# A change to a kernel

A Trainium2 kernel in Tile for eight cores. Each change is traced through the code before it is run; then its result is given, and at the end why.

## The inputs

From the reference program:

~~~python
D_MODEL = 1024
BATCH = 1
SEQ = 1024
DEPTH = 2
N_MIXERS = 2
N_GLA = (DEPTH + 1) // 2
N_DIFF = DEPTH // 2
GLA_HEADS = 4
GLA_DK = D_MODEL // 2
GLA_DV = D_MODEL
GLA_HK = GLA_DK // GLA_HEADS
GLA_HV = GLA_DV // GLA_HEADS
GLA_GATE_RANK = 16
GLA_TAU = 16.0
GLA_CHUNK = 64
DIFF_HEADS = 8
DIFF_HEAD_DIM = D_MODEL // (2 * DIFF_HEADS)
Q_BLOCK = 128
D_FF = -(-8 * D_MODEL // (3 * 256)) * 256
NORM_EPS = 1e-6
SUBLN_EPS = 1e-5
kernel_name = "hybrid_gla_diffattn_swiglu"
_drawn_inputs = setup_float32
def setup_float32(seed: int = 0) -> dict:
    key = jax.random.key(0)
    ks = jax.random.split(key, 20)
    D = D_MODEL
    def w(k, shape, fan_in):
        return jax.random.normal(k, shape, jnp.float32) * fan_in ** -0.5
    def gain(k, shape):
        return 1.0 + 0.02 * jax.random.normal(k, shape, jnp.float32)
    gla_in_w = 2 * GLA_DK + 2 * GLA_DV
    return {
        "x": jax.random.normal(ks[0], (BATCH, SEQ, D), jnp.float32),
        "gla_w_in": w(ks[1], (N_GLA, D, gla_in_w), D),
        "gla_w_gate_a": w(ks[2], (N_GLA, D, GLA_GATE_RANK), D),
        "gla_w_gate_b": w(ks[3], (N_GLA, GLA_GATE_RANK, GLA_DK), GLA_GATE_RANK),
        "gla_b_gate": 0.1 * jax.random.normal(ks[4], (N_GLA, GLA_DK), jnp.float32),
        "gla_norm": gain(ks[5], (N_GLA, GLA_HV)),
        "gla_w_out": w(ks[6], (N_GLA, GLA_DV, D), GLA_DV),
        "diff_w_in": w(ks[7], (N_DIFF, D, 3 * D), D),
        "diff_lam_q1": 0.1 * jax.random.normal(ks[8], (N_DIFF, DIFF_HEAD_DIM), jnp.float32),
        "diff_lam_k1": 0.1 * jax.random.normal(ks[9], (N_DIFF, DIFF_HEAD_DIM), jnp.float32),
        "diff_lam_q2": 0.1 * jax.random.normal(ks[10], (N_DIFF, DIFF_HEAD_DIM), jnp.float32),
        "diff_lam_k2": 0.1 * jax.random.normal(ks[11], (N_DIFF, DIFF_HEAD_DIM), jnp.float32),
        "diff_norm": gain(ks[12], (N_DIFF, 2 * DIFF_HEAD_DIM)),
        "diff_w_out": w(ks[13], (N_DIFF, D, D), D),
        "norm_mixer": gain(ks[14], (DEPTH, D)),
        "norm_ffn": gain(ks[15], (DEPTH, D)),
        "ffn_w_in": w(ks[16], (DEPTH, D, 2 * D_FF), D),
        "ffn_w_out": w(ks[17], (DEPTH, D_FF, D), D_FF),
        "norm_final": gain(ks[18], (D,)),
    }
def setup_float32(seed=0):
    import zlib
    import numpy as np
    out = dict(_drawn_inputs(seed))
    spreads = {}
    factors = {'gla_norm': 3.797,
     'diff_lam_k1': 8.0,
     'diff_lam_q2': 8.0,
     'diff_norm': 6.419,
     'norm_ffn': 2.761,
     'norm_final': 2.902}
    for name, (base, spread) in spreads.items():
        noise = np.random.default_rng([zlib.crc32(name.encode()), seed]).standard_normal(out[name].shape)
        drawn = base * np.exp(spread * noise) if base else spread * noise
        out[name] = __import__('jax').numpy.asarray(drawn.astype(out[name].dtype))
    for name, factor in factors.items():
        out[name] = (out[name] * factor).astype(out[name].dtype)
    return out
def setup_inputs():
    return {k: jnp.asarray(v).astype(jnp.bfloat16) for k, v in setup_float32(0).items()}
~~~

## The kernel

This version passes the check below. Parts that the changes do not touch are left out, as marked.

~~~python
import math
import ml_dtypes
import numpy as np
from concourse import bass, mybir
from concourse.libnrt import ArmIdentity
from concourse.masks import make_identity
from concourse.replica_groups import get_dma_mask_from_physical
BF = mybir.dt.bfloat16
F32 = mybir.dt.float32
ACT = mybir.ActivationFunctionType
ALU = mybir.AluOpType
AX = mybir.AxisListType
GROUPS = [list(range(8))]
LAMBDA_INIT = 0.8 - 0.6 * math.exp(-0.3)
F0 = 256
F1 = 96
def input_shard_spec():
    return {"x": (None, "core_a", None)}
def kernel(tc, ins, outs):
    nc = tc.nc
    out = outs[0]
    pid = nc.sync.partition_id()
    from contextlib import ExitStack
    with ExitStack() as ctx:
# ... lines 25 to 33 left out
        def psum_layout(**bufs):
            pstack.close()
            for nme, n in bufs.items():
                mm[nme] = pstack.enter_context(tc.psum_pool(name=f"ps_{nme}", bufs=n, reuse_waits="tile"))
        def bank(dt=F32, shape=None):
            return mm["bank"].tile(shape or [128, 512], dt, name="bank", tag="bank")
        psum_layout(bank=7)
        wsrc = cpool.tile([128, 512], BF, name="wsrc")
        nc.vector.memset(wsrc[:], 0.5)
        def warm(n):
            ps = bank()
            for i in range(n):
                nc.tensor.matmul(ps[:], lhsT=wsrc[:, 0:128], rhs=wsrc[:], start=(i == 0), stop=(i == n - 1))
# ... lines 47 to 57 left out
        cstb = cpool.tile([128, 512], BF, name="cstb")
        xh = wpool.tile([128, 4, 1024], BF, name="xh")
        xd = ins["x"][0].rearrange("(t p) c -> p t c", p=128)
        xraw = cpool.tile([128, 1024], BF, name="xraw")
        cols = [slice(256 * p, 256 * p + 256) for p in range(4)]
        nc.scalar.dma_start(out=xh[:, :, cols[0]], in_=xd[:, :, cols[0]])
        nc.sync.dma_start(out=xraw[:], in_=ins["x"][0][bass.ds((pid % 4) * 128, 128), :])
        vrow = cpool.tile([16, 128], BF, name="vrow")
        nc.scalar.dma_start(out=vrow[:], in_=ins["norm_mixer"].rearrange("a (k p) -> (a k) p", p=128))
        cst = cpool.tile([128, 128], F32, name="cst")
        ident_f = cst[:, 0:128]
        eyeb = cpool.tile([128, 128], BF, name="eyeb")
# ... lines 70 to 74 left out
        def sync_load(out, in_, gate=None):
            ld = nc.sync.dma_start(out=out, in_=in_)
            if gate is not None:
                tc.add_manual_dep(
                    ld.ins,
                    gate.ins.name,
                    mybir.DependencyInfo(mybir.DependencyClass.Sync, mybir.DependencyReason.DATA),
                    reason="weights queue behind the exchange",
                )
            return ld
        nc.scalar.dma_start(out=xh[:, :, cols[1]], in_=xd[:, :, cols[1]])
        for p in range(2, 4):
            nc.sync.dma_start(out=xh[:, :, cols[p]], in_=xd[:, :, cols[p]])
        NM = 16
        NV = 20
        vrow2 = cpool.tile([NV, 128], BF, name="vrow2")
        half = pid // 4
        head = pid % 4
        gw = ins["gla_w_in"][0].rearrange("(k p) c -> p k c", p=128)
        wga = wpool.tile([128, 8, 16], BF, name="wga")
        nc.scalar.dma_start(out=wga[:], in_=ins["gla_w_gate_a"][0].rearrange("(k p) c -> p k c", p=128))
        wk = wpool.tile([128, 8, 128], BF, name="wk")
        nc.sync.dma_start(out=wk[:], in_=gw[:, :, bass.ds(head * 128 + 512, 128)])
        flag = cpool.tile([128, 2], F32, name="flag")
        nc.sync.dma_start(out=flag[:], in_=flag_d[bass.ds(pid, 1)].rearrange("o p f -> (o p) f"))
        nc.sync.dma_start(out=vrow2[19:20, :], in_=ins["gla_b_gate"][:, bass.ds(head * 128, 128)])
        wb = wpool.tile([16, 128], BF, name="wb")
        nc.sync.dma_start(out=wb[:], in_=ins["gla_w_gate_b"][0][:, bass.ds(head * 128, 128)])
        nc.sync.dma_start(out=vrow2[0:16, :], in_=ins["norm_ffn"].rearrange("a (k p) -> (a k) p", p=128))
        nc.sync.dma_start(out=vrow2[16:17, :], in_=ins["diff_norm"][:, :])
        nc.sync.dma_start(out=vrow2[17:19, :], in_=ins["gla_norm"].rearrange("a (k p) -> (a k) p", p=128))
        wq = wpool.tile([128, 8, 128], BF, name="wq")
        wv = wpool.tile([128, 8, 256], BF, name="wv")
        wr = wpool.tile([128, 8, 256], BF, name="wr")
        wo_gla = wpool.tile([128, 8, 1024], BF, name="wo_gla", tag="womix")
        dw = ins["diff_w_in"][0].rearrange("(k p) c -> p k c", p=128)
        wdq = wpool.tile([128, 8, 128], BF, name="wdq")
        wdk = wpool.tile([128, 8, 128], BF, name="wdk")
        wdv = wpool.tile([128, 8, 128], BF, name="wdv")
        lam_in = cpool.tile([128, 4, 64], BF, name="lam_in")
        gfin = cpool.tile([128, 1024], BF, name="gfin")
        def load_ffn_in(layer, gate):
            w = ins["ffn_w_in"][layer].rearrange("(k p) c -> p k c", p=128)
            w0 = wpool.tile([128, 8, 2, F0], BF, name=f"fin0_{layer}", tag="fin0")
            w1 = wpool.tile([128, 8, 2, F1], BF, name=f"fin1_{layer}", tag="fin1")
            for u in range(2):
                sync_load(w0[:, :, u, :], w[:, :, bass.ds(pid * 352 + u * 2816, F0)], gate)
            for u in range(2):
                sync_load(w1[:, :, u, :], w[:, :, bass.ds(pid * 352 + u * 2816 + F0, F1)], gate)
            return w0, w1
        def load_ffn_out(layer, t, parts, gate):
            w = ins["ffn_w_out"][layer]
            for r in parts:
                if r < 8:
                    sync_load(
                        t[:, 2 * r : 2 * r + 2, :],
                        w[r * 352 : r * 352 + F0, :].rearrange("(t p) c -> p t c", p=128),
                        gate,
                    )
                    continue
                k = r - 8
                p = 0
                while p < 128:
                    flat = k * 128 + p
                    rr, c = divmod(flat, F1)
                    n = min(F1 - c, 128 - p)
                    row = rr * 352 + F0 + c
                    sync_load(t[p : p + n, 16 + k, :], w[row : row + n, :], gate)
                    p += n
        ones_f = cpool.tile([128, 128], F32, name="ones_f")
        nc.vector.memset(ones_f[:], 1.0)
        mhalf = cpool.tile([128, 8], F32, name="mhalf")
        nc.vector.memset(mhalf[:], -0.5)
        vcol = cpool.tile([128, NM + NV], F32, name="vcol")
        vps = bank(BF, shape=[128, NM])
        dnorm = cpool.tile([128, 1], F32, name="dnorm")
        nbg = cpool.tile([128, 1], F32, name="nbg")
        def more_vectors():
            vps = ptp.tile([128, NV], BF, name="vps2", tag="tp")
            nc.tensor.transpose(vps[:], vrow2[:], ident[0:NV, 0:NV])
            return vps
        def spread_vectors(vps):
            nc.vector.tensor_copy(vcol[:, NM : NM + NV], vps[:])
            nc.vector.tensor_scalar(nbg[:], vcol[:, 35:36], -1.0, None, ALU.mult)
            nc.vector.tensor_scalar(dnorm[:], vcol[:, 32:33], 1.0 - LAMBDA_INIT, None, ALU.mult)
        def rsqrt(out_ap, in_ap, n, eps):
            nc.gpsimd.tensor_scalar(out_ap, in_ap, 1.0 / n, eps, ALU.mult, ALU.add)
            nc.gpsimd.tensor_tensor(out_ap, out_ap, mhalf[:, 0 : out_ap.shape[-1]], ALU.pow)
        class Gather:
            pass
        phys = {a.logical: a.pa for a in (ArmIdentity(k, n=128) for k in range(128))}
        class Peers:
            def __init__(self, arm):
                self.arm = arm
                self.rank = arm.logical % 8
                self.base = arm.logical - self.rank
            def engines(self, src, dst):
                return get_dma_mask_from_physical(phys[self.base + src].phys, phys[self.base + dst].phys)
            def send(self, cc, out_ap, in_ap, sem, dst, local=None):
                cc.remote_dma(
                    out_ap,
                    in_ap,
                    remote_sem=sem,
                    local_sem=local,
                    pid=phys[self.base + dst].pnc,
                    routing_id=self.arm.pa.rid,
                    dma_engine_mask=self.engines(self.rank, dst),
                )
            def inc(self, srcs):
                return sum(self.engines(r, self.rank).bit_count() for r in srcs)
            def sent(self, dsts):
                return sum(self.engines(self.rank, r).bit_count() for r in dsts)
            def group(self):
                g = self.rank - self.rank % 4
                return range(g, g + 4)
        def each_core():
            for arm in tc.SwitchCoreId(engines=[mybir.EngineType.Pool], n=128):
                yield Peers(arm)
        def norm_gather(idx, pieces, produce, finish, gcol, with_rows, mid=None, early=None):
# ... lines 194 to 197 left out
            ss = apool.tile([128, np_], F32, name=f"ss{idx}", tag="ss")
            junk = apool.tile([128, 512], BF, name=f"sqj{idx}", tag="sqj")
            xt = apool.tile([128, 8 * 8 * 128], BF, name=f"xt{idx}", tag="xt")
# ... lines 201 to 205 left out
            pay = apool.tile([128, npay], F32, name=f"pay{idx}", tag="pay")
            pall = apool.tile([128, 8, npay], F32, name=f"pall{idx}", tag="pall")
# ... lines 208 to 213 left out
            ) as cc:
                produce(0, 0)
                produce(0, 1)
                for h, (k0, n) in enumerate(zip(starts, pieces)):
# ... lines 218 to 224 left out
                    tp = ptp.tile([128, n, 128], BF, name=f"tp{idx}_{h}", tag="tp")
# ... lines 226 to 230 left out
                    mine = apool.tile([128, n, 128], BF, name=f"mine{idx}_{h}", tag=f"mine{h}")
# ... lines 232 to 246 left out
                g.piece_trigger = cc.last_trigger
                if mid is not None:
                    mid(g)
                tot = apool.tile([128, 1], F32, name=f"tot{idx}", tag="tot")
# ... lines 251 to 253 left out
                if with_rows:
                    diag = apool.tile([128, 128], F32, name=f"diag{idx}", tag="diag")
                    nc.vector.tensor_scalar(diag[:], ident_f, rcol, None, ALU.mult)
                    rp = ptp.tile([128, 128], F32, name=f"rp{idx}", tag="tp")
                    nc.tensor.matmul(rp[:], lhsT=ones_f[:], rhs=diag[:], start=True, stop=True)
# ... lines 259 to 262 left out
                cc.wait_inc(cc.sems[np_], inc, acquire=[pall[:]])
            g.trigger = cc.last_trigger
            g.pall = pall
            g.own = rcol
            g.rcol = lambda t: pall[:, t, npay - 1 : npay]
            g.rows = lambda a, b: pall[:, a:b, 0:128]
            return g
        gstack = ExitStack()
        gpool = gstack.enter_context(tc.sbuf_pool(name="gla", bufs=1))
        rmask = gpool.tile([128, 4, 128], BF, name="rmask")
        Ko = gpool.tile([128, 4, 128], BF, name="Ko")
        A = gpool.tile([128, 4, 128], BF, name="A")
        nc.gpsimd.memset(rmask[:], 1.0)
        nc.gpsimd.memset(rmask[:, :, 0:1], 0.0)
        nc.gpsimd.memset(Ko[:, :, 64:128], 0.0)
        nc.gpsimd.memset(A[:, :, 0:64], 0.0)
        spj = gpool.tile([128, 1], F32, name="spj")
        nc.scalar.activation(spj[:], mhalf[:, 0:1], ACT.Square)
        xT = gpool.tile([128, 8, 4, 128], BF, name="xT")
        tok = lambda k, t: xT[:, k, t, :]
        mov = lambda k: xT[:, k]
        pay0 = gpool.tile([128, 1], F32, name="pay0")
        pall0 = gpool.tile([128, 8, 1], F32, name="pall0")
        tot0 = gpool.tile([128, 1], F32, name="tot0")
        sq0 = gpool.tile([128, 1024], BF, name="sq0")
        with tc.collective(replica_groups=GROUPS, shared_outs=[pall0[:]], sems=1) as cc:
            nc.scalar.activation(sq0[:], xraw[:], ACT.Square, accum_out=tot0[:])
            nc.scalar.activation(spj[:], mhalf[:, 0:1], ACT.Softplus)
            nc.gpsimd.tensor_scalar(pay0[:], tot0[:], 1.0 / 1024, 1e-6, ALU.mult, ALU.add)
            paid = nc.gpsimd.tensor_tensor(pay0[:], pay0[:], mhalf[:, 0:1], ALU.pow)
            inc = cc.remote_dma_broadcast_einops(
                pall0[:], pay0[:], remote_sem=cc.sems[0], repeat="R p f -> S p R f"
            )
            cc.wait_inc(cc.sems[0], inc, acquire=[pall0[:]])
            begun = cc.last_trigger
        for p in range(4):
            tp = bank(BF, shape=[128, 2, 4, 128])
            for kk in range(2):
                k = 2 * p + kk
                for t in range(4):
                    nc.tensor.transpose(tp[:, kk, t, :], xh[:, t, k * 128 : k * 128 + 128], ident)
            if p == 0:
                nc.tensor.transpose(vps[:], vrow[:], ident[0:NM, 0:NM])
                nc.vector.tensor_copy(vcol[:, 0:NM], vps[:])
            for kk in range(2):
                k = 2 * p + kk
                if p > 1 and kk == 1:
                    nc.scalar.activation(xT[:, k], tp[:, kk], ACT.Copy, scale=vcol[:, k : k + 1])
                else:
                    nc.vector.tensor_scalar(xT[:, k], tp[:, kk], vcol[:, k : k + 1], None, ALU.mult)
            if p < 3:
                warm(1)
        sync_load(wv[:], gw[:, :, bass.ds(head * 256 + 1024, 256)], paid)
        sync_load(wq[:], gw[:, :, bass.ds(head * 128, 128)], begun)
        sync_load(wr[:], gw[:, :, bass.ds(head * 256 + 2048, 256)], begun)
        sync_load(cstb[:, 128:512], cstb_d[:, 128:512], begun)
        sync_load(cst[:], cst_d[:, :], begun)
        for j in range(2):
            sync_load(
                wo_gla[:, 4 * j : 4 * j + 4, :],
                ins["gla_w_out"][0][j * 512 : j * 512 + 512, :].rearrange("(k p) c -> p k c", p=128),
                begun,
            )
        fout = wpool.tile([128, 22, 1024], BF, name="fout_0", tag="fout")
        def fview(t):
            return t[:].rearrange("p c l -> p (c l)")
        S16 = 1.0 / 16.0
        BIG = 1e36
        Sin = gpool.tile([128, 256], BF, name="Sin")
        scc = ctx.enter_context(ExitStack())
        oTm = apool.tile([128, 4, 256], BF, name="oTm", tag="oT")
        ssr = apool.tile([128, 4], F32, name="ssr")
        cc = scc.enter_context(tc.collective(replica_groups=GROUPS, shared_outs=[Sin[:], oTm[:], ssr[:]], sems=4))
        zp = bank(shape=[128, 4, 16])
        kp = bank(shape=[128, 4, 128])
        def project(ps, w, ks_):
            for k in ks_:
                nc.tensor.matmul(ps[:], lhsT=w[:, k, :], rhs=mov(k), start=(k == 0), stop=(k == 7))
        vv = more_vectors()
        for k in range(8):
            for t in range(4):
                nc.tensor.matmul(
                    zp[:, t, :], lhsT=tok(k, t), rhs=wga[:, k, :], start=(k == 0 and t == 0), stop=(k == 7 and t == 3)
                )
        project(kp, wk, range(4))
        rl = gpool.tile([128, 4, 1], F32, name="rl")
        rhi = gpool.tile([128, 4, 1], F32, name="rhi")
        nc.vector.tensor_scalar(rhi[:], pall0[:, 4:8], flag[:, 0:1], None, ALU.mult)
        nc.vector.scalar_tensor_tensor(rl[:], pall0[:, 0:4], flag[:, 1:2], rhi[:], ALU.mult, ALU.add)
        zb = gpool.tile([128, 4, 16], BF, name="zb")
        nc.vector.tensor_tensor(zb[:], zp[:], rl[:].broadcast_to([128, 4, 16]), ALU.mult)
        spread_vectors(vv)
        r2 = gpool.tile([128, 4], F32, name="r2")
        nc.gpsimd.tensor_tensor(r2[:], rl[:, :, 0], rl[:, :, 0], ALU.mult)
        epsr = apool.tile([128, 1], F32, name="epsr")
        nc.gpsimd.tensor_tensor(epsr[:], pay0[:], pay0[:], ALU.mult)
        zps = ptp.tile([16, 4, 128], BF, name="zps", tag="tp")
        for t in range(4):
            nc.tensor.transpose(zps[:, t, :], zb[:, t, :], ident)
        zT = gpool.tile([16, 4, 128], BF, name="zT")
        nc.vector.tensor_copy(zT[:], zps[:])
        vz = gpool.tile([128, 4, 256], BF, name="vz")
        vps = [bank(shape=[128, 2, 256]) for _ in range(2)]
        def value(t, ks_=range(8)):
            for k in ks_:
                nc.tensor.matmul(vps[t // 2][:, t % 2, :], lhsT=tok(k, t), rhs=wv[:, k, :], start=(k == 0), stop=(k == 7))
        up = bank()
        nc.tensor.matmul(up[:], lhsT=wb[:], rhs=fview(zT), start=True, stop=True)
        project(kp, wk, range(4, 8))
        value(0)
        value(1)
        value(2)
        value(3)
        u = gpool.tile([128, 4, 128], F32, name="u")
        nc.scalar.activation(fview(u), up[:], ACT.Softplus, scale=-1.0, bias=nbg[:])
        nc.scalar.activation(spj[:], mhalf[:, 0:1], ACT.Exp)
        C = gpool.tile([128, 4, 128], F32, name="C")
        C4 = C[:].rearrange("p c (b l) -> p c b l", b=2)
        Do = gpool.tile([128, 4, 64], F32, name="Do")
        D = gpool.tile([128, 4, 2, 64], F32, name="D")
        bC = gpool.tile([128, 4, 1], F32, name="bC")
        for h in range(2):
            cs = slice(2 * h, 2 * h + 2)
            flat = slice(256 * h, 256 * h + 256)
            nc.vector.tensor_tensor_scan(fview(C)[:, flat], fview(rmask)[:, flat], fview(u)[:, flat], 0.0, ALU.mult, ALU.add)
            nc.vector.tensor_scalar(bC[:, cs], C[:, cs, 127:128], -S16, None, ALU.mult)
        nc.gpsimd.tensor_tensor(D[:], C4, C4[:, :, :, 31:32].broadcast_to([128, 4, 2, 64]), ALU.subtract)
        nc.gpsimd.tensor_tensor(Do[:], C4[:, :, 0, :], C4[:, :, 1, 31:32].broadcast_to([128, 4, 64]), ALU.subtract)
        bf = lambda nme, shape: gpool.tile(shape, BF, name=nme)
        Eq, Ed, Ekd, Ek = (bf(n, [128, 4, 128]) for n in ("Eq", "Ed", "Ekd", "Ek"))
        Qe, Qp, Qd, Kd, Ke, KeT = (bf(n, [128, 4, 128]) for n in ("Qe", "Qp", "Qd", "Kd", "Ke", "KeT"))
        Eo = bf("Eo", [128, 4, 64])
        dec = gpool.tile([128, 4, 1], F32, name="dec")
        Dh = D[:].rearrange("p c b l -> p (c b l)")
        P = gpool.tile([128, 4], F32, name="P")
        for t in range(2):
            nc.vector.tensor_scalar(vz[:, t, :], vps[0][:, t, :], r2[:, t : t + 1], None, ALU.mult)
        for c in range(4):
            nc.scalar.activation(Ek[:, c, :], C[:, c, :], ACT.Exp, scale=S16, bias=bC[:, c, :])
        for h in range(2):
            cs = slice(2 * h, 2 * h + 2)
            nc.vector.tensor_tensor(Ke[:, cs], Ek[:, cs], kp[:, cs], ALU.mult)
        nc.scalar.activation(dec[:], bC[:], ACT.Exp)
        nc.scalar.activation(fview(Ekd), Dh, ACT.Exp, scale=S16)
        for t in range(2, 4):
            nc.scalar.activation(vz[:, t, :], vps[1][:, t - 2, :], ACT.Copy, scale=r2[:, t : t + 1])
        ktp = ptp.tile([128, 4, 128], BF, name="ktp", tag="tp")
        for c in range(4):
            nc.tensor.transpose(ktp[:, c, :], Ke[:, c, :], ident)
        nc.vector.tensor_copy(KeT[:], ktp[:])
        nc.vector.scalar_tensor_tensor(Kd[:], Ekd[:], BIG, kp[:], ALU.min, ALU.mult)
        qp = bank(shape=[128, 4, 128])
        project(qp, wq, range(2))
        nc.gpsimd.tensor_copy(P[:, 0:1], flag[:, 0:1])
        for c in range(1, 4):
            nc.gpsimd.tensor_tensor(P[:, c : c + 1], P[:, c - 1 : c], dec[:, c - 1, :], ALU.mult)
        S = gpool.tile([128, 2, 256], F32, name="S")
        Sb = bf("Sb", [128, 3, 256])
        Sout = bf("Sout", [128, 256])
        kv = [bank(shape=[128, 2, 256]) for _ in range(2)]
        for c in range(4):
            nc.tensor.matmul(kv[c // 2][:, c % 2, :], lhsT=KeT[:, c, :], rhs=vz[:, c, :], start=True, stop=True)
        nc.scalar.activation(S[:, 0, :], kv[0][:, 0, :], ACT.Copy)
        nc.vector.scalar_tensor_tensor(S[:, 0, :], S[:, 0, :], dec[:, 1, :], kv[0][:, 1, :], ALU.mult, ALU.add)
        nc.vector.scalar_tensor_tensor(S[:, 1, :], S[:, 0, :], dec[:, 2, :], kv[1][:, 0, :], ALU.mult, ALU.add)
        gone = nc.vector.scalar_tensor_tensor(Sout[:], S[:, 1, :], dec[:, 3, :], kv[1][:, 1, :], ALU.mult, ALU.add)
        for peer in each_core():
            peer.send(cc, Sin[:], Sout[:], cc.sems[0], peer.rank ^ 4)
            cc.wait_inc(cc.sems[0], peer.inc([peer.rank ^ 4]), acquire=[Sin[:]])
        fin = load_ffn_in(0, gone)
        project(qp, wq, range(2, 8))
        nc.scalar.activation(Eo[:], Do[:], ACT.Exp, scale=S16)
        nc.scalar.activation(fview(Ed), Dh, ACT.Exp, scale=-S16)
        nc.scalar.activation(Eq[:], C[:], ACT.Exp, scale=-S16)
        nc.vector.tensor_tensor(Ko[:, :, 0:64], Eo[:], kp[:, :, 0:64], ALU.mult)
        nc.vector.scalar_tensor_tensor(Qd[:], Ed[:], BIG, qp[:], ALU.min, ALU.mult)
        nc.vector.tensor_tensor(Qe[:], Eq[:], qp[:], ALU.mult)
        nc.scalar.activation(spj[:], mhalf[:, 0:1], ACT.Silu)
        nc.scalar.activation(Sb[:, 0, :], kv[0][:, 0, :], ACT.Copy)
        for c in range(2):
            nc.scalar.activation(Sb[:, c + 1, :], S[:, c, :], ACT.Copy)
        sr = bf("sr", [128, 4, 256])
        rps = {}
        def gate(c):
            rps[c] = rps[0] if c == 1 else bank(shape=[128, 2, 256])
            for k in range(8):
                nc.tensor.matmul(rps[c][:, c % 2, :], lhsT=tok(k, c), rhs=wr[:, k, :], start=(k == 0), stop=(k == 7))
        def gate_out(c):
            nc.scalar.activation(sr[:, c, :], rps[c][:, c % 2, :], ACT.Silu, scale=rl[:, c, :])
        gate(0)
        pd = bank(shape=[128, 4, 128])
        for c in range(4):
# ... lines 455 to 467 left out
        for c in range(4):
            nc.scalar.activation(Qp[:, c, :], Qe[:, c, :], ACT.Copy, scale=P[:, c : c + 1])
        nc.vector.reciprocal(epsr[:], epsr[:])
        nc.vector.tensor_scalar(epsr[:], epsr[:], 128e-6, None, ALU.mult)
        gate(1)
        gate_out(0)
        gate_out(1)
        po = [bank(shape=[128, 2, 256]) for _ in range(2)]
        for c in range(4):
            ps = po[c // 2][:, c % 2, :]
            nc.tensor.matmul(ps, lhsT=A[:, c, :], rhs=vz[:, c, :], start=(c % 2 == 0), stop=False)
            if c:
                nc.tensor.matmul(ps, lhsT=Qe[:, c, :], rhs=Sb[:, c - 1, :], start=False, stop=False)
        og = bf("og", [128, 4, 256])
        sq = bf("sq", [128, 256])
        ssg = gpool.tile([128, 4], F32, name="ssg")
        for c in range(4):
            nc.tensor.matmul(
                po[c // 2][:, c % 2, :], lhsT=Qp[:, c, :], rhs=Sin[:], start=False, stop=(c % 2 == 1)
            )
        gate(2)
        gate(3)
        for c in range(4):
            nc.scalar.activation(sq[:], po[c // 2][:, c % 2, :], ACT.Square, accum_out=ssg[:, c : c + 1])
        nc.vector.tensor_tensor(og[:, 0:2, :], po[0][:], sr[:, 0:2, :], ALU.mult)
        for c in range(2, 4):
            gate_out(c)
            oged = nc.vector.tensor_tensor(og[:, c, :], po[1][:, c - 2, :], sr[:, c, :], ALU.mult)
        warm(11)
        for peer in each_core():
# ... lines 498 to 502 left out
            inc = peer.inc(peer.group())
            cc.wait_inc(cc.sems[2], inc, acquire=[ssr[:]])
            cc.wait_inc(cc.sems[1], inc, acquire=[oTm[:]])
            cc.wait_inc(cc.sems[3], 2 * peer.sent(peer.group()), acquire_for_writing=[og[:], ssg[:]])
        scc.close()
        gstack.close()
        load_ffn_out(0, fout, range(3), oged)
        rh = apool.tile([128, 4], F32, name="rh")
        nc.gpsimd.tensor_scalar(rh[:], ssr[:], 1.0 / 256, epsr[:], ALU.mult, ALU.add)
        for h in range(2):
            sl = slice(2 * h, 2 * h + 2)
            nc.gpsimd.tensor_tensor(rh[:, sl], rh[:, sl], mhalf[:, 0:2], ALU.pow)
        dgs = []
        for h in range(2):
            dg = apool.tile([128, 2, 128], BF, name=f"dg{h}", tag="dg", bufs=2)
            nc.vector.tensor_scalar(dg[:, 0, :], ident, rh[:, 2 * h : 2 * h + 1], None, ALU.mult)
            nc.scalar.activation(dg[:, 1, :], ident, ACT.Copy, scale=rh[:, 2 * h + 1 : 2 * h + 2])
            dgs.append(dg)
        oT = []
        for h in range(2):
# ... lines 523 to 528 left out
            oT.append([apool.tile([128, 2, 128], BF, name=f"oTg{h}{j}") for j in range(2)])
            nc.vector.tensor_scalar(oT[h][0][:], ps[:, 0], vcol[:, 33:34], None, ALU.mult)
            nc.scalar.activation(oT[h][1][:], ps[:, 1], ACT.Copy, scale=vcol[:, 34:35])
        x = cpool.tile([128, 1024], F32, name="xres")
        xb = apool.tile([128, 1024], BF, name="xb")
        class Out:
            def __init__(self, prev, pieces):
                self.prev = prev
                self.pieces = pieces
                ends = [128 * sum(pieces[: i + 1]) for i in range(len(pieces))]
                self.sl = [slice(e - 128 * n, e) for e, n in zip(ends, pieces)]
                self.acc = {}
            def bank(self, p):
                if p not in self.acc:
                    self.acc[p] = bank(shape=[128, 128 * self.pieces[p]])
                return self.acc[p]
            def finish(self, p, want_b=True):
                sl = self.sl[p]
                def after():
                    nc.vector.tensor_tensor(x[:, sl], self.acc[p][:], self.prev[:, sl], ALU.add)
                if want_b:
                    nc.vector.tensor_tensor(xb[:, sl], self.acc[p][:], self.prev[:, sl], ALU.add)
                return xb[:, sl], after
        class GlaOut(Out):
            def produce(self, p, part):
                for r in range(4 * part, 4 * part + 4):
                    nc.tensor.matmul(
                        self.bank(p)[:],
                        lhsT=oT[r // 4][r % 2][:, r // 2 % 2, :],
                        rhs=wo_gla[:, r, self.sl[p]],
                        start=(r == 0),
                        stop=(r == 7),
                    )
        class FfnStart:
            def __init__(self, w0):
                self.w0 = w0
            def __call__(self, g):
                self.pss = {t: bank(shape=[128, 2, F0]) for t in range(5)}
                for t in range(5):
                    for k in g.ks[0]:
                        nc.tensor.matmul(
                            self.pss[t][:], lhsT=g.tok(k, t), rhs=self.w0[:, k], start=(k == 0), stop=(k == 7)
                        )
        def ffn(layer, hg, fin, begun, fout, extra, pieces, loads):
            w0, w1 = fin
            hid = [
                apool.tile([128, 8, F0], BF, name=f"hid0_{layer}", tag="hid0"),
                apool.tile([128, 8, F1], BF, name=f"hid1_{layer}", tag="hid1"),
            ]
            rec = [
                apool.tile([128, 8, F0], BF, name=f"rec0_{layer}", tag="rec0"),
                apool.tile([128, 8, F1], BF, name=f"rec1_{layer}", tag="rec1"),
# ... lines 581 to 583 left out
            def turn(gi):
# ... lines 585 to 587 left out
                dst = apool.tile([128, n, 128], BF, name=f"hT{layer}_{gi}", tag=f"hT{gi}")
# ... lines 589 to 597 left out
            for g, (w, F) in enumerate(((w0, F0), (w1, F1))):
                for ts in (range(5), range(5, 8)):
# ... lines 600 to 609 left out
                    for t in ts:
                        sg = apool.tile([128, F], BF, name=f"sg{layer}_{g}_{t}", tag=f"sg{g}", bufs=3)
# ... lines 612 to 615 left out
                    if g == 0 and ts[0] == 0:
                        extra()
                    if g == 1 and ts[0] == 0:
                        turn(0)
                        turn(1)
# ... lines 621 to 626 left out
            class FfnOut(Out):
                def mms(self, p, ts):
                    for t in ts:
                        nc.tensor.matmul(
                            self.bank(p)[:],
                            lhsT=hT[t],
                            rhs=fout[:, t, self.sl[p]],
                            start=(t == 0),
                            stop=(t == 21),
                        )
                def produce(self, p, part):
                    if p == 0 and part == 0:
                        self.mms(0, range(16))
                        self.mms(1, range(16))
                        turn(2)
                        turn(3)
                    lo = 16 if p < 2 else 0
                    if p > 0:
                        self.mms(p, range(lo, lo + 4) if part == 0 else range(lo + 4, 22))
                    elif part == 0:
                        self.mms(p, range(lo, 22))
            return FfnOut(x, pieces)
        go = GlaOut(xraw, [1, 2, 2, 3])
        begun = FfnStart(fin[0])
        h1 = norm_gather(1, go.pieces, go.produce, go.finish, 16, False, early=begun)
        dstack = ExitStack()
        dpool = dstack.enter_context(tc.sbuf_pool(name="diff", bufs=1, reuse_waits="tile"))
        qa = [dpool.tile([128, 1024], BF, name=f"qa{a}") for a in range(2)]
        ka = [dpool.tile([128, 1024], BF, name=f"ka{a}") for a in range(2)]
        MROW = (64, 0)
        vx = dpool.tile([128, 8, 129], BF, name="vx")
        mxp = [dpool.tile([128, 8, 128], BF, name=f"mxp{a}") for a in range(2)]
        def clear():
            for a in range(2):
                lo = slice(64, 128) if a == 0 else slice(0, 64)
                nc.gpsimd.memset(qa[a][lo, :], 0.0)
                nc.gpsimd.memset(ka[a][lo, :], 0.0)
                nc.gpsimd.memset(ka[a][MROW[a] : MROW[a] + 1, :], -1.0)
                nc.gpsimd.memset(mxp[a][:], 0.0)
            nc.gpsimd.memset(vx[:, :, 128:129], 1.0)
        load_ffn_out(0, fout, range(3, 8), h1.trigger)
        def diff_loads(g, trigger):
            if g == 0:
                load_ffn_out(0, fout, range(8, 14), trigger)
                return
            sync_load(wdk[:], dw[:, :, bass.ds(pid * 128 + 1024, 128)], trigger)
            sync_load(wdq[:], dw[:, :, bass.ds(pid * 128, 128)], trigger)
            sync_load(wdv[:], dw[:, :, bass.ds(pid * 128 + 2048, 128)], trigger)
            for i, nme in enumerate(["diff_lam_q1", "diff_lam_k1", "diff_lam_q2", "diff_lam_k2"]):
                sync_load(lam_in[:, i, :], ins[nme][:, :].broadcast_to([128, 64]), trigger)
        ff = ffn(0, h1, fin, begun, fout, clear, [2, 2, 2, 2], diff_loads)
        tok4 = lambda ap: ap.rearrange("p (c l) -> p c l", l=128)
        kb = [bank() for _ in range(2)]
        qb = [bank() for _ in range(2)]
        def qk_part(h, piece):
            for w, bs, hh in ((wdk, kb, 0), (wdq, qb, 0), (wdk, kb, 1), (wdq, qb, 1)):
                for k in h.ks[piece]:
                    nc.tensor.matmul(bs[hh][:], lhsT=w[:, k, :], rhs=h.mov(k, hh), start=(k == 0), stop=(k == 7))
        def attn_mid(h):
            for piece in range(2):
                qk_part(h, piece)
        h2 = norm_gather(2, ff.pieces, ff.produce, ff.finish, 8, True, attn_mid)
        qk_part(h2, 2)
        qk_part(h2, 3)
        wo_diff = wpool.tile([128, 8, 1024], BF, name="wo_diff", tag="womix")
        for j in range(2):
            sync_load(
                wo_diff[:, 4 * j : 4 * j + 4, :],
                ins["diff_w_out"][0][j * 512 : j * 512 + 512, :].rearrange("(k p) c -> p k c", p=128),
                h2.trigger,
            )
        fin = load_ffn_in(1, h2.trigger)
        fout = wpool.tile([128, 22, 1024], BF, name="fout_1", tag="fout")
        load_ffn_out(1, fout, range(14), h2.trigger)
        sync_load(gfin[:], ins["norm_final"].rearrange("(o d) -> o d", o=1).broadcast_to([128, 1024]), h2.trigger)
        lprod = cpool.tile([128, 2, 64], F32, name="lprod")
        nc.vector.tensor_tensor(lprod[:], lam_in[:, 0::2, :], lam_in[:, 1::2, :], ALU.mult)
        lsum = cpool.tile([128, 2], F32, name="lsum")
        nc.vector.reduce_sum(lsum[:], lprod[:], axis=AX.X)
        lexp = cpool.tile([128, 2], F32, name="lexp")
        nc.scalar.activation(lexp[:], lsum[:], ACT.Exp)
        neglam = cpool.tile([128, 1], F32, name="neglam")
# ... lines 709 to 711 left out
        def evac(hh):
            for dst, bs in ((ka, kb), (qa, qb)):
                for a in range(2):
                    pr = slice(64 * a, 64 * a + 64)
                    nc.vector.tensor_tensor(
                        tok4(dst[a][pr, hh * 512 : hh * 512 + 512]),
                        tok4(bs[hh][pr, :]),
                        h2.pall[pr, 4 * hh : 4 * hh + 4, 0:128],
                        ALU.mult,
                    )
        def best(i, a):
            ps = mm["wide"].tile([128, 8, 128], F32, name="wide", tag="wide")
# ... lines 724 to 736 left out
        def rows(i):
            ps = ptp.tile([128, 2, 128], F32, name="mrow", tag="tp")
            for a in range(2):
                nc.tensor.matmul(ps[:, a, :], lhsT=mxp[a][:, i, :], rhs=ident, start=True, stop=True)
            for a in range(2):
                mr = MROW[a]
                nc.scalar.activation(qa[a][mr : mr + 1, i * 128 : i * 128 + 128], ps[mr : mr + 1, a, :], ACT.Copy)
        PT = [dpool.tile([128, 36 * 128], BF, name=f"PT{a}") for a in range(2)]
        offs = [i * (i + 1) // 2 * 128 for i in range(8)]
# ... lines 746 to 763 left out
        od = dpool.tile([128, 8, 128], F32, name="od")
        ORDER = [1, 3, 5, 7, 6, 4, 2, 0]
        GRP = ((0, 4), (4, 6), (6, 8))
        ssd = [dpool.tile([128, b - a], F32, name=f"ssd{a}") for a, b in GRP]
        rsd = dpool.tile([128, 8, 2], F32, name="rsd")
        odT = dpool.tile([128, 8, 128], BF, name="odT")
        pos = {}
        def ssq(n):
            g = 0 if n < 4 else n // 2 - 1
            return ssd[g][:, n - GRP[g][0] : n - GRP[g][0] + 1]
        def values(n):
# ... lines 775 to 782 left out
            if n < 5:
                pos[n] = dpool.tile([128, 2, 129], F32, name=f"pos{n}", tag="pos", bufs=3)
# ... lines 785 to 787 left out
        def recip(n):
            nc.vector.reciprocal(rsd[:, n, :], pos[n][:, :, 128])
        def weigh(n):
            o1 = dpool.tile([128, 128], F32, name=f"o1_{n}", tag="o1", bufs=3)
            eng = nc.gpsimd if n < 5 else nc.vector
            eng.tensor_scalar(o1[:], pos[n][:, 1, 0:128], rsd[:, n, 1:2], neglam[:], ALU.mult, ALU.mult)
            return o1
        def combine(n, o1):
            nc.vector.scalar_tensor_tensor(
                od[:, n, :], pos[n][:, 0, 0:128], rsd[:, n, 0:1], o1[:], ALU.mult, ALU.add
            )
        def square(n):
            sqd = dpool.tile([128, 128], F32, name=f"sqd{n}", tag="sqd", bufs=2)
            nc.vector.scalar_tensor_tensor(
                sqd[:], od[:, n, :], 1.0, od[:, n, :], ALU.mult, ALU.mult, accum_out=ssq(n)
            )
        def subroot(g):
            rsqrt(ssd[g][:], ssd[g][:], 128, 1e-5)
        def subnorm(g):
            lo, hi = GRP[g]
            idx = sorted(range(lo, hi), key=lambda n: ORDER[n])
            otp = ptp.tile([128, 4, 128], BF, name="otp", tag="tp")
            for m, n in enumerate(idx):
                ob = dpool.tile([128, 128], BF, name=f"ob{n}", tag="ob", bufs=3)
# ... lines 812 to 818 left out
        def project_v(c0):
            ps = bank(shape=[128, 4, 128])
            for j in range(4):
                for k in range(8):
                    nc.tensor.matmul(
                        ps[:, j, :], lhsT=h2.tok(k, c0 + j), rhs=wdv[:, k, :], start=(k == 0), stop=(k == 7)
                    )
            for j in range(4):
                nc.scalar.activation(vx[:, c0 + j, 0:128], ps[:, j, :], ACT.Copy, scale=h2.rcol(c0 + j))
# ... lines 828 to 879 left out
        oT2 = apool.tile([128, 8, 128], BF, name="oT2", tag="oT")
# ... lines 881 to 887 left out
            def produce(self, p, part):
                for r in range(4 * part, 4 * part + 4):
                    nc.tensor.matmul(
                        self.bank(p)[:],
                        lhsT=oT2[:, r, :],
                        rhs=wo_diff[:, r, self.sl[p]],
                        start=(r == 0),
                        stop=(r == 7),
                    )
        do = DiffOut(x, [1, 2, 2, 3])
        begun = FfnStart(fin[0])
        h3 = norm_gather(3, do.pieces, do.produce, do.finish, 24, False, early=begun)
        ff = ffn(1, h3, fin, begun, fout, lambda: None, [2, 2, 3, 1], lambda g, trigger: None)
        fss = apool.tile([128, 4], F32, name="fss")
        fj = apool.tile([128, 512], BF, name="fj", tag="sqj")
        ypool = ctx.enter_context(tc.sbuf_pool(name="y", bufs=1, reuse_waits="tile"))
        xg = ypool.tile([128, 1024], F32, name="xg")
        y = [ypool.tile([128, 256], BF, name=f"y{h}") for h in range(4)]
        yall = [ypool.tile([128, 8, 256], BF, name=f"yall{h}") for h in range(4)]
        with tc.collective(replica_groups=GROUPS, shared_outs=[t[:] for t in yall], sems=4) as cc:
# ... lines 908 to 916 left out
            ftot = apool.tile([128, 1], F32, name="ftot")
# ... lines 918 to 935 left out
~~~

## The check

Each version is built for the chip and then run in the instruction-level simulator with its race detector on. The run must end, and the outputs must be finite and agree with the reference within bounds. A version can fail by a data race, a semaphore race, a deadlock, NaN or inf, wrong values, a read of memory that it has not written, or a refusal by the build. The simulator fills memory that was never written with NaN and refuses most reads of bytes that still belong to an earlier tile. Tile gives a tile its slot at its first write; tiles of one tag take their slots in the order in which the code first writes them, while other ready work may be reordered; a deadlock over slots is found when the kernel is built.

## Change 1, to the kernel above

~~~diff
--- before.py
+++ after.py
@@ -92,9 +92,9 @@
         head = pid % 4
         gw = ins["gla_w_in"][0].rearrange("(k p) c -> p k c", p=128)
         wga = wpool.tile([128, 8, 16], BF, name="wga")
-        nc.scalar.dma_start(out=wga[:], in_=ins["gla_w_gate_a"][0].rearrange("(k p) c -> p k c", p=128))
+        nc.sync.dma_start(out=wga[:], in_=ins["gla_w_gate_a"][0].rearrange("(k p) c -> p k c", p=128))
         wk = wpool.tile([128, 8, 128], BF, name="wk")
-        nc.sync.dma_start(out=wk[:], in_=gw[:, :, bass.ds(head * 128 + 512, 128)])
+        nc.sync.dma_start(out=wk[:, 0:4], in_=gw[:, 0:4, bass.ds(head * 128 + 512, 128)])
         flag = cpool.tile([128, 2], F32, name="flag")
         nc.sync.dma_start(out=flag[:], in_=flag_d[bass.ds(pid, 1)].rearrange("o p f -> (o p) f"))
         nc.sync.dma_start(out=vrow2[19:20, :], in_=ins["gla_b_gate"][:, bass.ds(head * 128, 128)])
@@ -119,9 +119,10 @@
             w1 = wpool.tile([128, 8, 2, F1], BF, name=f"fin1_{layer}", tag="fin1")
             for u in range(2):
                 sync_load(w0[:, :, u, :], w[:, :, bass.ds(pid * 352 + u * 2816, F0)], gate)
-            for u in range(2):
-                sync_load(w1[:, :, u, :], w[:, :, bass.ds(pid * 352 + u * 2816 + F0, F1)], gate)
-            return w0, w1
+            def rest(gate):
+                for u in range(2):
+                    sync_load(w1[:, :, u, :], w[:, :, bass.ds(pid * 352 + u * 2816 + F0, F1)], gate)
+            return (w0, w1), rest
         def load_ffn_out(layer, t, parts, gate):
             w = ins["ffn_w_out"][layer]
             for r in parts:
@@ -286,10 +287,9 @@
         tot0 = gpool.tile([128, 1], F32, name="tot0")
         sq0 = gpool.tile([128, 1024], BF, name="sq0")
         with tc.collective(replica_groups=GROUPS, shared_outs=[pall0[:]], sems=1) as cc:
-            nc.scalar.activation(sq0[:], xraw[:], ACT.Square, accum_out=tot0[:])
-            nc.scalar.activation(spj[:], mhalf[:, 0:1], ACT.Softplus)
+            squared = nc.scalar.activation(sq0[:], xraw[:], ACT.Square, accum_out=tot0[:])
             nc.gpsimd.tensor_scalar(pay0[:], tot0[:], 1.0 / 1024, 1e-6, ALU.mult, ALU.add)
-            paid = nc.gpsimd.tensor_tensor(pay0[:], pay0[:], mhalf[:, 0:1], ALU.pow)
+            nc.gpsimd.tensor_tensor(pay0[:], pay0[:], mhalf[:, 0:1], ALU.pow)
             inc = cc.remote_dma_broadcast_einops(
                 pall0[:], pay0[:], remote_sem=cc.sems[0], repeat="R p f -> S p R f"
             )
@@ -306,23 +306,27 @@
                 nc.vector.tensor_copy(vcol[:, 0:NM], vps[:])
             for kk in range(2):
                 k = 2 * p + kk
-                if p > 1 and kk == 1:
+                if p > 0 and kk == 1:
                     nc.scalar.activation(xT[:, k], tp[:, kk], ACT.Copy, scale=vcol[:, k : k + 1])
                 else:
                     nc.vector.tensor_scalar(xT[:, k], tp[:, kk], vcol[:, k : k + 1], None, ALU.mult)
             if p < 3:
                 warm(1)
-        sync_load(wv[:], gw[:, :, bass.ds(head * 256 + 1024, 256)], paid)
+        nc.scalar.activation(spj[:], mhalf[:, 0:1], ACT.Softplus)
+        sync_load(wk[:, 4:8], gw[:, 4:8, bass.ds(head * 128 + 512, 128)], squared)
+        sync_load(wv[:], gw[:, :, bass.ds(head * 256 + 1024, 256)], squared)
         sync_load(wq[:], gw[:, :, bass.ds(head * 128, 128)], begun)
         sync_load(wr[:], gw[:, :, bass.ds(head * 256 + 2048, 256)], begun)
         sync_load(cstb[:, 128:512], cstb_d[:, 128:512], begun)
         sync_load(cst[:], cst_d[:, :], begun)
-        for j in range(2):
-            sync_load(
-                wo_gla[:, 4 * j : 4 * j + 4, :],
-                ins["gla_w_out"][0][j * 512 : j * 512 + 512, :].rearrange("(k p) c -> p k c", p=128),
-                begun,
-            )
+        def load_wo(parts, gate):
+            for j in parts:
+                sync_load(
+                    wo_gla[:, 2 * j : 2 * j + 2, :],
+                    ins["gla_w_out"][0][j * 256 : j * 256 + 256, :].rearrange("(k p) c -> p k c", p=128),
+                    gate,
+                )
+        load_wo(range(3), begun)
         fout = wpool.tile([128, 22, 1024], BF, name="fout_0", tag="fout")
         def fview(t):
             return t[:].rearrange("p c l -> p (c l)")
@@ -338,20 +342,18 @@
         def project(ps, w, ks_):
             for k in ks_:
                 nc.tensor.matmul(ps[:], lhsT=w[:, k, :], rhs=mov(k), start=(k == 0), stop=(k == 7))
-        vv = more_vectors()
         for k in range(8):
             for t in range(4):
                 nc.tensor.matmul(
                     zp[:, t, :], lhsT=tok(k, t), rhs=wga[:, k, :], start=(k == 0 and t == 0), stop=(k == 7 and t == 3)
                 )
-        project(kp, wk, range(4))
+        project(kp, wk, range(2))
         rl = gpool.tile([128, 4, 1], F32, name="rl")
         rhi = gpool.tile([128, 4, 1], F32, name="rhi")
         nc.vector.tensor_scalar(rhi[:], pall0[:, 4:8], flag[:, 0:1], None, ALU.mult)
         nc.vector.scalar_tensor_tensor(rl[:], pall0[:, 0:4], flag[:, 1:2], rhi[:], ALU.mult, ALU.add)
         zb = gpool.tile([128, 4, 16], BF, name="zb")
         nc.vector.tensor_tensor(zb[:], zp[:], rl[:].broadcast_to([128, 4, 16]), ALU.mult)
-        spread_vectors(vv)
         r2 = gpool.tile([128, 4], F32, name="r2")
         nc.gpsimd.tensor_tensor(r2[:], rl[:, :, 0], rl[:, :, 0], ALU.mult)
         epsr = apool.tile([128, 1], F32, name="epsr")
@@ -361,6 +363,8 @@
             nc.tensor.transpose(zps[:, t, :], zb[:, t, :], ident)
         zT = gpool.tile([16, 4, 128], BF, name="zT")
         nc.vector.tensor_copy(zT[:], zps[:])
+        project(kp, wk, range(2, 4))
+        spread_vectors(more_vectors())
         vz = gpool.tile([128, 4, 256], BF, name="vz")
         vps = [bank(shape=[128, 2, 256]) for _ in range(2)]
         def value(t, ks_=range(8)):
@@ -372,7 +376,6 @@
         value(0)
         value(1)
         value(2)
-        value(3)
         u = gpool.tile([128, 4, 128], F32, name="u")
         nc.scalar.activation(fview(u), up[:], ACT.Softplus, scale=-1.0, bias=nbg[:])
         nc.scalar.activation(spj[:], mhalf[:, 0:1], ACT.Exp)
@@ -395,20 +398,21 @@
         dec = gpool.tile([128, 4, 1], F32, name="dec")
         Dh = D[:].rearrange("p c b l -> p (c b l)")
         P = gpool.tile([128, 4], F32, name="P")
-        for t in range(2):
-            nc.vector.tensor_scalar(vz[:, t, :], vps[0][:, t, :], r2[:, t : t + 1], None, ALU.mult)
         for c in range(4):
             nc.scalar.activation(Ek[:, c, :], C[:, c, :], ACT.Exp, scale=S16, bias=bC[:, c, :])
         for h in range(2):
             cs = slice(2 * h, 2 * h + 2)
             nc.vector.tensor_tensor(Ke[:, cs], Ek[:, cs], kp[:, cs], ALU.mult)
+        for t in range(2):
+            nc.vector.tensor_scalar(vz[:, t, :], vps[0][:, t, :], r2[:, t : t + 1], None, ALU.mult)
         nc.scalar.activation(dec[:], bC[:], ACT.Exp)
         nc.scalar.activation(fview(Ekd), Dh, ACT.Exp, scale=S16)
-        for t in range(2, 4):
-            nc.scalar.activation(vz[:, t, :], vps[1][:, t - 2, :], ACT.Copy, scale=r2[:, t : t + 1])
         ktp = ptp.tile([128, 4, 128], BF, name="ktp", tag="tp")
         for c in range(4):
             nc.tensor.transpose(ktp[:, c, :], Ke[:, c, :], ident)
+        value(3)
+        for t in range(2, 4):
+            nc.scalar.activation(vz[:, t, :], vps[1][:, t - 2, :], ACT.Copy, scale=r2[:, t : t + 1])
         nc.vector.tensor_copy(KeT[:], ktp[:])
         nc.vector.scalar_tensor_tensor(Kd[:], Ekd[:], BIG, kp[:], ALU.min, ALU.mult)
         qp = bank(shape=[128, 4, 128])
@@ -429,7 +433,8 @@
         for peer in each_core():
             peer.send(cc, Sin[:], Sout[:], cc.sems[0], peer.rank ^ 4)
             cc.wait_inc(cc.sems[0], peer.inc([peer.rank ^ 4]), acquire=[Sin[:]])
-        fin = load_ffn_in(0, gone)
+        load_wo(range(3, 4), gone)
+        fin, rest = load_ffn_in(0, gone)
         project(qp, wq, range(2, 8))
         nc.scalar.activation(Eo[:], Do[:], ACT.Exp, scale=S16)
         nc.scalar.activation(fview(Ed), Dh, ACT.Exp, scale=-S16)
@@ -506,7 +511,8 @@
             cc.wait_inc(cc.sems[3], 2 * peer.sent(peer.group()), acquire_for_writing=[og[:], ssg[:]])
         scc.close()
         gstack.close()
-        load_ffn_out(0, fout, range(3), oged)
+        rest(oged)
+        load_ffn_out(0, fout, range(2), oged)
         rh = apool.tile([128, 4], F32, name="rh")
         nc.gpsimd.tensor_scalar(rh[:], ssr[:], 1.0 / 256, epsr[:], ALU.mult, ALU.add)
         for h in range(2):
@@ -664,7 +670,7 @@
                 nc.gpsimd.memset(ka[a][MROW[a] : MROW[a] + 1, :], -1.0)
                 nc.gpsimd.memset(mxp[a][:], 0.0)
             nc.gpsimd.memset(vx[:, :, 128:129], 1.0)
-        load_ffn_out(0, fout, range(3, 8), h1.trigger)
+        load_ffn_out(0, fout, range(2, 8), h1.trigger)
         def diff_loads(g, trigger):
             if g == 0:
                 load_ffn_out(0, fout, range(8, 14), trigger)
@@ -695,7 +701,8 @@
                 ins["diff_w_out"][0][j * 512 : j * 512 + 512, :].rearrange("(k p) c -> p k c", p=128),
                 h2.trigger,
             )
-        fin = load_ffn_in(1, h2.trigger)
+        fin, rest = load_ffn_in(1, h2.trigger)
+        rest(h2.trigger)
         fout = wpool.tile([128, 22, 1024], BF, name="fout_1", tag="fout")
         load_ffn_out(1, fout, range(14), h2.trigger)
         sync_load(gfin[:], ins["norm_final"].rearrange("(o d) -> o d", o=1).broadcast_to([128, 1024]), h2.trigger)
~~~

### Trace

1. The hunks in order.
 - `wga` load: queue changes from `nc.scalar` to `nc.sync`. The ungated `wk` load is cut to `wk[:, 0:4]`.
 - `load_ffn_in`: the `w1` loads move into a closure `rest(gate)`; the return value becomes `(w0, w1), rest`.
 - Norm collective: `squared` names the ScalarE Square, `paid` is no longer bound, and the `spj` Softplus leaves the block.
 - `xT` loop: ScalarE takes kk = 1 for p > 0 instead of p > 1.
 - After the loop: `spj` Softplus, then `wk[:, 4:8]` and `wv` gated by `squared`. `wo_gla` loads in quarters, three on `begun`.
 - `project(kp, ...)` is split 2 + 2 + 4. The `vps2` transpose (`ptp`, tag `tp`) moves behind `zps`.
 - `value(3)` moves behind the `ktp` transposes. The `vz` evacuations move on VectorE and ScalarE.
 - Last `wo_gla` quarter on `gone`; `rest(oged)`; `fout` parts split 2 and 6 instead of 3 and 5; layer 1 calls `rest(h2.trigger)`.

2. Is `wk` whole before it is read? First load: `out=wk[:, 0:4]` from `gw[:, 0:4, bass.ds(head * 128 + 512, 128)]`, shape [128, 4, 128] on both sides. Second: `wk[:, 4:8]` from `gw[:, 4:8, ...]`, same columns. The readers are k = 0..1, 2..3 and 4..7. The third reader, `project(kp, wk, range(4, 8))`, is traced after the second load, so it takes a read-after-write dependency on that DMA. All eight slabs have a writer before their reader.

3. Can the gate `squared` stall SP for ever? It is `nc.scalar.activation(sq0[:], xraw[:], ACT.Square, accum_out=tot0[:])`. Its inputs are `xraw`, loaded on SP ahead of the gated loads. On ScalarE only DMA issues and the `spj` Square precede it in the printed code. SP therefore waits on something that needs nothing later on SP. The handle is used as `gate.ins.name`, the form already used with `gone`, a VectorE handle. `paid` has no other printed reader. If the accumulating Square were two instructions, naming either one would only shift timing, since the loads read DRAM and write `wk` and `wv`.

4. Does `wga` on SP lose anything? It precedes `wk` there, is ungated, and is read by the `zp` matmuls through a tracked tile. Nothing that it needs is queued on SP after it.

5. `xT` at p = 1: could two engines meet in one bank? `tp` is [128, 2, 4, 128] in BF, 2048 bytes per partition, exactly one bank. VectorE reads `tp[:, 0]` into k = 2, ScalarE reads `tp[:, 1]` into k = 3. The Trainium skill says that any two engines in one bank and quadrant at once raise a collision, reads included. Tile serializes a same-bank pair of engines within a tensor, so the pair is ordered. The scale `vcol[:, 3:4]` lies in columns 0..15, written at p = 0. p = 2 and p = 3 use the same split with k = 5 and 7.

6. `spj` Softplus now follows the xT copies. Its operands `spj` and `mhalf` are both alive, and the write follows the earlier `spj` write on the same engine. No reader uses the value in the printed lines.

7. The `kp` accumulation: start only at k = 0, stop only at k = 7. Between the parts, PE runs `zps` transposes into `ptp`, the `vps2` transpose into `ptp`, and `up` into its own bank. `first_mm` clears bits only in its own 2 KiB bank, and two live tiles never share one. The bits of `kp` survive, and the order k = 0, 1, 2, 3, 4..7 stays intact.

8. Tag `tp`: does the new order make a slot cycle? First writes are now `zps`, `vps2`, `ktp`. The pool's depth is not printed; taking the tightest depth of one slot: `zps` is released by `nc.vector.tensor_copy(zT[:], zps[:])`, which needs only the transposes. `vps2` then takes the slot and is released by the `vcol` copy in `spread_vectors`. `ktp` follows `Ke`, which needs `Ek`, `C` and `u`, and `u` needs `nbg` from that same `spread_vectors`. Each release comes before the next claim. Both vector rows loads of `vrow2` (0:16, 16, 17:19, 19) are ungated on SP, covering all 20 rows.

9. Is `nbg` written before `u` reads it? `spread_vectors(more_vectors())` stands ahead of `nc.scalar.activation(fview(u), up[:], ... bias=nbg[:])`. The later columns 33 and 34 have still later printed readers. The order holds.

10. `value(3)`: does its start flag damage `value(2)`? Both use bank `vps[1]`, halves of 256 columns. At t = 3, k = 0 the start clears the bank's bits but not its data. Group t = 2 ended at k = 7 earlier and gets no more matmuls, so its sums stay. Both `vz` copies of t = 2 and 3 are traced after `value(3)`, so none reads half a result.

11. Does moving `value(3)` make a cycle across engines? PE: `ktp` transposes, then `value(3)`. The transposes wait for `Ke` on VectorE, which waits for `Ek` on ScalarE, traced before the `vz` copies there. ScalarE then waits for `value(3)`. VectorE does `Ke`, `vz` 0 and 1 (from `vps[0]`, finished), then `KeT`. The kv matmuls need `KeT` and `vz`, all earlier. No edge runs backward.

12. Bank slots, seven of tag `bank`. After the setup, first writes are `zp`, `kp`, `up`, `vps[0]`, `vps[1]`, `qp`, `kv[0]`, `kv[1]`, the same order as before. The eighth needs one returned: `zp` is freed by `zb`, `up` by `u`, long before. Longer life of `vps[1]` ends at the `vz` copies, which precede kv. At kv the live ones are `kp`, `qp`, `kv[0]` and `kv[1]`: four of seven.

13. `wo_gla` coverage: j = 0 writes slabs 0:2 from rows 0:256, j = 2 writes 4:6 from 512:768, j = 3 writes 6:8 from 768:1024. `range(3)` and `range(3, 4)` give j = 0..3 once each. `GlaOut.produce` comes after both calls. The gate `gone` needs `dec`, `KeT` and `vz`; `wv` and `wq` were queued on SP earlier, so SP cannot block its own gate.

14. `w1`: who writes it before the FFN? `fin, rest = load_ffn_in(0, gone)` binds `fin` to the tuple, so `fin[0]` and `w0, w1 = fin` still fit. `rest(oged)` runs after `gstack.close()`, ahead of `ffn(0, ...)`; `w1` lives in `wpool`, not `gpool`. The two u trips write `w1[:, :, 0]` and `w1[:, :, 1]`. `FfnStart` reads only `w0`. `oged` depends on `sr`, thus `wr`, loaded on `begun` earlier. Layer 1 calls `rest(h2.trigger)` at once, so tag `fin1` is first written layer 0 then layer 1.

15. `fout` parts: `range(2)`, `range(2, 8)`, `range(8, 14)` give 0..13 once each. Part 2 moves from `oged` to `h1.trigger`, and its readers are in `FfnOut.mms`, traced later. The bodies of `norm_gather` and `ffn` are partly left out, but the moved loads touch only tiles whose writers are tracked.

16. Semaphores of the collectives: `wait_inc` counts, sends and `sems` are untouched. The Softplus leaving the block takes no wait with it, and the `pay0` power that feeds the broadcast stays before it.

17. No fault was found. The riskiest new access is the split `vps[1]` evacuation with `value(3)` late; it is closed by the `vz` loop for t = 2, 3 standing behind `value(3)`. Next is `w1`, closed by `rest(oged)`. The forecast is that the version should pass.

Verdict before the run: it passes the check (chance of passing: 88 in 100).

### Result

The version passed the check.

## Why change 1 passed

A near version read memory that it had not written, or went out of bounds:

~~~text
concourse.bass_interp.WorkerFailure: Worker process crashed during simulation: 1 (exit code 1), 2 (exit code 1), 3 (exit code 1), 4 (exit code 1), 5 (exit code 1), 6 (exit code 1), 7 (exit code 1), 8 (exit code 1)
Worker 1 raised RuntimeError: Attempt to read data for psum tensor bank_325 (id: 15) accessed memory that's potentially conflicting with
- bank_234 (line 39, id: 8)
(The other workers' errors are in this exception's `raised`, and on stderr.)
~~~

From that version to this one:

~~~diff
--- before.py
+++ after.py
@@ -408,10 +408,10 @@
         nc.scalar.activation(dec[:], bC[:], ACT.Exp)
         nc.scalar.activation(fview(Ekd), Dh, ACT.Exp, scale=S16)
-        for t in range(2, 4):
-            nc.scalar.activation(vz[:, t, :], vps[1][:, t - 2, :], ACT.Copy, scale=r2[:, t : t + 1])
         ktp = ptp.tile([128, 4, 128], BF, name="ktp", tag="tp")
         for c in range(4):
             nc.tensor.transpose(ktp[:, c, :], Ke[:, c, :], ident)
         value(3)
+        for t in range(2, 4):
+            nc.scalar.activation(vz[:, t, :], vps[1][:, t - 2, :], ACT.Copy, scale=r2[:, t : t + 1])
         nc.vector.tensor_copy(KeT[:], ktp[:])
         nc.vector.scalar_tensor_tensor(Kd[:], Ekd[:], BIG, kp[:], ALU.min, ALU.mult)
~~~

The easiest place to break is the second half of `vps[1]`. `value(2)` writes `vps[1][:, 0, :]` and `value(3)` writes `vps[1][:, 1, :]`. The change moves `value(3)` behind the four `ktp` transposes, so the `vz` copy for t = 3 had to move as well; the t = 2 copy, in the same loop, moves with it. Both stand directly after `value(3)`, so Tile records the t = 3 copy as a read after those eight matmuls and makes ScalarE wait for them.

The near version differs only in that loop: it stands before `ktp`, hence before `value(3)`. There `vz[:, 3, :]` is traced as a read of `vps[1][:, 1, :]` ahead of its only writer. Tile then orders the matmuls behind the read and cannot supply the value. The tile got its slot at the first write, by `value(2)`, so the other half of the bank still held the bytes of an earlier tile.

The message says exactly that kind of thing: a read of `bank_325` touched memory conflicting with `bank_234`. It does not name the tile as `vps[1]`, but no other line differs, and the only tile of tag `bank` that the moved lines read is `vps[1]`. The deciding rules are the check's refusal to read an earlier tile's bytes, and Tile's ordering of accesses as the code traces them.

No chip run was made. On a chip the early copy would probably take stale PSUM data into `vz[:, 3, :]` (not run).

The trace in hindsight. The forecast was right, and step 10 decided it: "Both `vz` copies of t = 2 and 3 are traced after `value(3)`". Step 17 named the same line as the riskiest access, and the near version's run fails where that order is reversed.

Step 8 is false in one count: "Both vector rows loads of `vrow2`" should be four loads, of 16, 1, 2 and 1 rows, which make 20.

Step 8 also had to take the tightest `ptp` depth, since the depth is not printed, and step 15 passes over left-out bodies of `norm_gather` and `ffn`. The pass settles at the build that no slot cycle over tag `tp` or `bank` arises, and in the simulator that the regated loads arrive in time.

To carry over. When a matmul group that fills one half of a PSUM tile is moved later, check that every evacuation of that half moves behind it in the code, because Tile will order a read traced earlier ahead of the write.
